# A change to a kernel

A Trainium2 kernel in raw Bass. Each change is traced through the code before it is run; then its result is given, and at the end why.

## The inputs

From the reference program:

~~~python
D_MODEL = 1024
BATCH = 1
SEQ = 512
DEPTH = 2
PLE_DIM = 256
HEAD_DIM = 64
CHUNK = 128
A_HEADS = 4
A_WIDTH = A_HEADS * HEAD_DIM
B_HEADS = 6
B_WIDTH = B_HEADS * HEAD_DIM
RET_THETA = 10000.0
C_HEADS = 6
C_KV_HEADS = 2
C_GROUP = C_HEADS // C_KV_HEADS
C_WIDTH = C_HEADS * HEAD_DIM
C_KV_WIDTH = C_KV_HEADS * HEAD_DIM
WINDOW = 128
ROPE_THETA = 500000.0
ROPE_DIM = HEAD_DIM // 4
MIX_WIDTH = A_WIDTH + B_WIDTH + C_WIDTH
IN_SIZES = (A_WIDTH, A_WIDTH, B_WIDTH, B_WIDTH, B_WIDTH, B_WIDTH, C_WIDTH, C_KV_WIDTH, C_KV_WIDTH)
IN_WIDTH = 2 * A_WIDTH + 4 * B_WIDTH + C_WIDTH + 2 * C_KV_WIDTH
D_FF = ((8 * D_MODEL + 3 * 256 - 1) // (3 * 256)) * 256
EPS = 1e-6
NEG_INF = -1e30
kernel_name = 'hymba_style_gmlp_retention_swa_hybrid'
_drawn_inputs = setup_inputs
def setup_inputs(seed: int = 0) -> dict:
    key = jax.random.key(seed)
    ks = jax.random.split(key, 19)
    f32 = jnp.float32
    def nrm(k, shape, scale):
        return jax.random.normal(k, shape, f32) * scale
    def gain(k, shape):
        return 1.0 + 0.1 * jax.random.normal(k, shape, f32)
    return {
        'x': nrm(ks[0], (BATCH, SEQ, D_MODEL), 1.0),
        'p': nrm(ks[1], (DEPTH, BATCH, SEQ, PLE_DIM), 1.0),
        'norm_mix_pre': gain(ks[2], (DEPTH, D_MODEL)),
        'w_in': nrm(ks[3], (DEPTH, D_MODEL, IN_WIDTH), D_MODEL ** -0.5),
        'gmlp_ln_w': gain(ks[4], (DEPTH, A_WIDTH)),
        'gmlp_ln_b': nrm(ks[5], (DEPTH, A_WIDTH), 0.02),
        'gmlp_ws': nrm(ks[6], (DEPTH, A_HEADS, CHUNK, CHUNK), CHUNK ** -0.5),
        'gmlp_bs': 1.0 + nrm(ks[7], (DEPTH, A_HEADS, CHUNK), 0.1),
        'ret_gn_w': gain(ks[8], (DEPTH, B_WIDTH)),
        'attn_sinks': nrm(ks[9], (DEPTH, C_HEADS), 0.5),
        'w_out': nrm(ks[10], (DEPTH, MIX_WIDTH, D_MODEL), MIX_WIDTH ** -0.5),
        'norm_mix_post': gain(ks[11], (DEPTH, D_MODEL)),
        'norm_ffn_pre': gain(ks[12], (DEPTH, D_MODEL)),
        'w_ffn_in': nrm(ks[13], (DEPTH, D_MODEL, 2 * D_FF), D_MODEL ** -0.5),
        'w_ffn_out': nrm(ks[14], (DEPTH, D_FF, D_MODEL), D_FF ** -0.5),
        'norm_ffn_post': gain(ks[15], (DEPTH, D_MODEL)),
        'w_ple_gate': nrm(ks[16], (DEPTH, D_MODEL, D_MODEL), D_MODEL ** -0.5),
        'w_ple_proj': nrm(ks[17], (DEPTH, PLE_DIM, D_MODEL), PLE_DIM ** -0.5),
        'ple_norm': gain(ks[18], (DEPTH, D_MODEL)),
    }
def setup_inputs(seed=0):
    import zlib
    import numpy as np
    out = dict(_drawn_inputs(seed))
    spreads = {}
    factors = {'gmlp_ln_b': 6.022, 'attn_sinks': 3.251}
    for name, (base, spread) in spreads.items():
        noise = np.random.default_rng([zlib.crc32(name.encode()), seed]).standard_normal(out[name].shape)
        drawn = base * np.exp(spread * noise) if base else spread * noise
        out[name] = jnp.asarray(drawn.astype(out[name].dtype))
    for name, factor in factors.items():
        out[name] = (out[name] * factor).astype(out[name].dtype)
    return out
~~~

## The kernel

This version passes the check below. Parts that the changes do not touch are left out, as marked.

~~~python
import numpy as np
import concourse.bass as bass
from concourse import mybir
F32 = mybir.dt.float32
F32R = mybir.dt.float32r
BF16 = mybir.dt.bfloat16
I32 = mybir.dt.int32
ALU = mybir.AluOpType
ACT = mybir.ActivationFunctionType
AX = mybir.AxisListType
P = 128
D = 1024
S = 512
TILES = S // P
KD = D // P
HD = 64
A_HEADS = 4
B_HEADS = 6
C_HEADS = 6
BW = B_HEADS * HD
AW = A_HEADS * HD
FF = 2816
FCH = FF // P
PLE = 256
EPS = 1e-6
NEG = -1e30
SLOTS = 3
PLAIN = 3
RAWS = 5
PIECE = 1024
GROUPS = {
# ... lines 32 to 39 left out
GNAMES = list(GROUPS)
def plan_strips():
    strips = []
    for g, (_, width) in GROUPS.items():
        n = 1 if width == 256 else 2
        strips += [("in", g, i) for i in range(n)]
    strips += [("out", None, i) for i in (3, 2, 1, 0)]
    strips += [("ffn", None, j) for j in range(FCH)]
    strips += [("fo", None, i) for i in range(FCH // 2)]
    strips += [("ple", None, 0)]
    strips += [("gate", None, i) for i in range(4)]
    return strips
STRIPS = plan_strips()
NS = len(STRIPS)
SIDX = {s: i for i, s in enumerate(STRIPS)}
F0 = SIDX[("ffn", None, 0)]
FO0 = SIDX[("fo", None, 0)]
FAST = range(PLAIN, FCH)
NF = len(FAST)
LAST = FCH - 1
def slot_of(g):
    layer, s = divmod(g, NS)
    return (layer * (NS - NF + 1) + (s if s < FO0 else s - NF + 1)) % SLOTS
def plan_products():
    order = []
    for j in FAST:
        order += [(1, j), (5, j), (6, j)]
        order += [(7, j - 1)] if j > PLAIN else []
        order += [(3, j), (2, j)]
        order += [(4, j - 1)] if j > PLAIN else []
    return order + [(7, LAST), (4, LAST)]
PRODUCTS = plan_products()
OPERANDS = ["A11", "A12", "S1", "S3", "A22", "S2", "S4"]
LEFT = {1: "A11", 2: "A12", 3: "S4", 4: "A22", 5: "S1", 6: "S2", 7: "S3"}
RIGHT = {1: (0, 0), 2: (1, 0), 3: (1, 1)}
USED_BY = {left: p for p, left in LEFT.items()}
COMBOS = ["S1", "S2", "S4", "S3"]
LOWS = ["A11", "S1", "S2", "S4"]
def plan_mixers():
    at = {}
    def put(u, *e):
        at.setdefault(u, []).append(e)
# ... lines 82 to 101 left out
    def add(*e, lay=None):
        ev.append((layer if lay is None else lay, e))
    def mm(strip, m, lay=None):
        add("mm", strip, m, lay=lay)
    def close(strip):
        add("conv", SIDX[strip] + SLOTS)
# ... lines 108 to 242 left out
ACT_EVAC = ["ckv", "cq", "bv", "a", "bg"]
DVE_EVAC = ["bk", "bq"]
POSTS = ["mix", "ffn", "ple"]
TSTAGES = ["mix", "ffn", "gate"]
# ... lines 247 to 249 left out
    def angles(half, theta):
        inv = (1.0 / (f(theta) ** (np.arange(half, dtype=f) / f(half)))).astype(f)
        a = (pos[:, None] * inv[None, :]).astype(f).reshape(TILES, P, half).transpose(1, 0, 2)
        return np.cos(a).astype(f).reshape(P, -1), np.sin(a).astype(f).reshape(P, -1)
# ... lines 254 to 264 left out
TABLE_COLS = {}
# ... lines 266 to 270 left out
TABLE_W = _at
def build_trunk(nc, depth, x_in, p_t, pre_mix, w_in, ln_w, ln_b, ws_t, bs_t, gn_w, sinks, w_out,
                post_mix, pre_ffn, w_ffn_in, w_ffn_out, post_ffn, w_gate, w_ple, ple_norm,
                table, later, out):
    KB = 1024
    BASE = (nc.sbuf_base + 31) // 32 * 32
    def place(name, shape, dt, kb):
        return nc.alloc_sbuf_tensor_at(name, shape, dt, offset=BASE + int(kb * KB))
    x = place("x", [P, TILES, D], F32, 0)
    h_hi = place("h_hi", [P, KD, S], F32R, 16)
    h_lo = place("h_lo", [P, KD, S], F32R, 32)
    T_hi = place("T_hi", [P, 4, 4, S // 2], F32R, 48)
    T_lo = place("T_lo", [P, 4, 4, S // 2], F32R, 64)
# ... lines 284 to 296 left out
    raw = [place(f"raw{i}", [P, PIECE], F32, (136, 140, 144, 212, 216)[i]) for i in range(RAWS)]
    w_hi = [place(f"w_hi{i}", [P, 2 * PIECE], F32R, 148 + 8 * i) for i in range(SLOTS)]
    w_lo = [place(f"w_lo{i}", [P, 2 * PIECE], F32R, 172 + 8 * i) for i in range(SLOTS)]
    post_w = place("post_w", [P, D], F32, 196)
    mix_col = place("mix_col", [P, KD], F32, 204.21875)
    tab = place("tab", [P, TABLE_W], F32, 200)
    later_m = place("later_m", [P, P], I32, 204.75)
# ... lines 304 to 308 left out
    silu_g = place("silu_g", [P, S], F32, 205.75)
    y_hi = place("y_hi", [P, KD, S], F32R, 48)
    still = place("still", [P, 512], BF16, 48)
    y_lo = place("y_lo", [P, KD, S], F32R, 64)
    bg = place("bg", [P, TILES, BW], F32, 80)
    bv = place("bv", [P, TILES, BW], F32, 86)
# ... lines 315 to 347 left out
    p_lo = place("p_lo", [P, 2, S], F32R, 76)
    sig = place("sig", [P, D], F32, 80)
    def T_(name):
        a, b = TABLE_COLS[name]
        return tab[:, a:b]
    tiny_at = [0]
    def small(n):
        a = tiny_at[0]
        tiny_at[0] += n
        return tiny[:, a:a + n]
# ... lines 358 to 382 left out
    banks = [nc.alloc_psum_tensor(f"bank{i}", [P, 512], F32) for i in range(8)]
    sems = {}
    def sem(name):
        sems[name] = nc.alloc_semaphore(name)
        return sems[name]
# ... lines 388 to 437 left out
    pt_copied0 = sem("pt_copied0")
    dv_ready = sem("dv_ready")
    swa_o = sem("swa_o")
    swa_yr = sem("swa_yr")
    ret_T = sem("ret_T")
    ret_kqT = sem("ret_kqT")
    ret_sc = sem("ret_sc")
    ret_scm = sem("ret_scm")
    ret_o = sem("ret_o")
    ret_kv = sem("ret_kv")
    ret_state = sem("ret_state")
    ret_oread = sem("ret_oread")
    ret_v = sem("ret_v")
    ret_r = sem("ret_r")
    ret_yr = sem("ret_yr")
    y_T = sem("y_T")
    y_hi_ready = sem("y_hi_ready")
    y_lo_ready = sem("y_lo_ready")
    ws_ready = sem("ws_ready")
    gm_v = sem("gm_v")
    gm_r = sem("gm_r")
    gm_vn = sem("gm_vn")
    gm_mix = sem("gm_mix")
    gm_ya = sem("gm_ya")
    silu_ready = sem("silu_ready")
    prod_ready = sem("prod_ready")
    h_raw_ready = sem("h_raw_ready")
    t_raw = sem("t_raw")
    t_hi = sem("t_hi")
    t_lo = sem("t_lo")
    st_mm = sem("st_mm")
    st_comb = sem("st_comb")
    st_hi = sem("st_hi")
    st_lo = sem("st_lo")
    st_one = sem("st_one")
    st_two = sem("st_two")
    st_five = sem("st_five")
    st_v = sem("st_v")
    st_c12 = sem("st_c12")
    st_c22 = sem("st_c22")
    st_silu1 = sem("st_silu1")
    st_silu2 = sem("st_silu2")
    st_mid1 = sem("st_mid1")
    st_mid2 = sem("st_mid2")
    mid_hi_ready = sem("mid_hi_ready")
    mid_lo_ready = sem("mid_lo_ready")
    p_hi_ready = sem("p_hi_ready")
    p_lo_ready = sem("p_lo_ready")
    sig_ready = sem("sig_ready")
    last_half = sem("last_half")
    last_sig = sem("last_sig")
    last_x = sem("last_x")
    pool_step = sem("pool_step")
    pool_init = sem("pool_init")
    dve_step = sem("dve_step")
    schedule = plan_schedule(depth)
    order_mm = {(layer, *e[1:]): i for i, (layer, e) in enumerate(
        [entry for entry in schedule if entry[1][0] == "mm"])}
    last_use = {layer * NS + SIDX[strip]: i for (layer, strip, _), i in order_mm.items()}
    order_yT = []
    for layer, e in schedule:
        if e[0] in ("swa_yT", "ret_yT", "gmlp_yT"):
            order_yT += [(layer, e)] * (2 if e[0] == "gmlp_yT" else 1)
    def y_count(layer, e):
        return len(order_yT) - order_yT[::-1].index((layer, e))
    order_T = [(layer, *e[1:]) for layer, e in schedule if e[0] == "T"]
    def t_count(layer, stage, m, half=1):
        return 2 * order_T.index((layer, stage, m)) + half + 1
    order_post = [(layer, *e[1:]) for layer, e in schedule if e[0] == "post"]
    def post_count(layer, stage, m):
        return order_post.index((layer, stage, m)) + 1
    def post_used(n):
        layer, stage, m = order_post[n - 1]
        if stage == "ple":
            return ple_ready, layer * TILES + m + 1
        return x_new, x_count(layer, stage, m)
    def x_count(layer, stage, m):
        return layer * 3 * TILES + TSTAGES.index(stage) * TILES + m + 1
    def pre_count(layer, stage, m):
        return layer * 2 * TILES + (TILES if stage == "ffn" else 0) + m + 1
    def xn_count(layer, m):
        return layer * TILES + m + 1
    def mm_count(layer, strip, m):
        return order_mm[(layer, strip, m)] + 1
    def used_count(g):
        return last_use[g] + 1
    def st_count(layer, p, j):
        return layer * len(PRODUCTS) + PRODUCTS.index((p, j)) + 1
    def nth(layer, j):
        return layer * NF + j - PLAIN + 1
    def freed(layer, name, j):
        if j - 2 in FAST:
            return st_mm, st_count(layer, USED_BY[name], j - 2)
        first = OPERANDS.index(name) < 4
        if j == PLAIN:
            return mm_done, used_count(layer * NS + F0)
        return mm_done, used_count(layer * NS + F0 + (1 if first else 2))
    def operand(layer, name, j, n=512):
        i = OPERANDS.index(name)
        g = layer * NS + F0
        if (j - PLAIN) % 2 == 0:
            slot = slot_of(g)
            three = (w_hi[slot], w_lo[slot], w_sum[slot]) if i < 4 else (ext_hi, ext_lo, ext_sum)
        else:
            slot = slot_of(g + (1 if i < 4 else 2))
            three = w_hi[slot], w_lo[slot], w_sum[slot]
        c = slice(i % 4 * 512, i % 4 * 512 + n)
        return [t[:, c] for t in three]
    def st_bank(p, j):
        return banks[{1: 0, 2: 0, 5: 2, 3: 2, 6: 4, 7: 4, 4: 4}[p] + j % 2]
    def mid_hi(k):
        if k < 4:
            half = (h_hi, h_lo)[k // 2]
            return half[:, k % 2 * 2:k % 2 * 2 + 2, S // 2:S]
        if k < 12:
            return (h_hi[:, k, :] if k < 8 else h_lo[:, k - 4, :]).rearrange("p (h t) -> p h t", h=2)
        return mid_T[:, k - 12, :].rearrange("p (h t) -> p h t", h=2)
    def mid_free(layer, k):
        if k < 4:
            return mm_done, used_count(layer * NS + F0 + PLAIN - 1)
        return st_mm, st_count(layer, 2, LAST) if k < 12 else st_count(layer, 4, LAST)
    def group_final(gname):
        n = 1 if GROUPS[gname][1] == 256 else 2
        return ("in", gname, n - 1)
    def evac(layer, gname, m):
        if gname in ACT_EVAC:
            return evac_act, layer * 4 * len(ACT_EVAC) + 4 * ACT_EVAC.index(gname) + m + 1
        return evac_dve, layer * 4 * len(DVE_EVAC) + 4 * DVE_EVAC.index(gname) + m + 1
    def pieces(g):
        layer, (kind, name, i) = g // NS, STRIPS[g % NS]
        def view(w, k0, kn, c0, cn):
            return w[layer, k0 * P:(k0 + kn) * P, c0:c0 + cn].rearrange("(k p) c -> p k c", p=P)
        if kind == "in":
            c0, width = GROUPS[name]
            kn = KD // (1 if width == 256 else 2)
            return [view(w_in, i * kn + j * kn // 2, kn // 2, c0, width) for j in range(2)]
        if kind == "ffn":
            return [view(w_ffn_in, 0, KD, j * FF + i * P, P) for j in range(2)]
        w = {"out": w_out, "fo": w_ffn_out, "gate": w_gate, "ple": w_ple}[kind]
        return [view(w, 2 * i + j, 1, 0, D) for j in range(2)]
    def piece_size(g):
        kind, name, _ = STRIPS[g % NS]
        return GROUPS[name][1] * (4 if GROUPS[name][1] == 256 else 2) if kind == "in" else PIECE
    QUARTERS = [slice(q * D // 4, (q + 1) * D // 4) for q in range(4)]
    def ends(layer, m):
        return layer == depth - 1 and m == TILES - 1
    def in_parts(g, j):
        kind, name, i = STRIPS[g % NS]
        n = piece_size(g)
        if kind == "out" and 2 <= 2 * i + j < 5:
            return [(slice(0, n), gn_col[:, 2 * i + j - 2:2 * i + j - 1])]
        if kind != "in":
            return [(slice(0, n), None)]
        width = GROUPS[name][1]
        kn = n // width
        k0 = (i * 2 + j) * kn
        return [(slice(k * width, (k + 1) * width), mix_col[:, k0 + k:k0 + k + 1]) for k in range(kn)]
    def swa_bank(c, g):
        return banks[4 + 2 * (c % 2) + g]
    def ret_y_bank(c):
        return banks[7] if c < TILES - 1 else banks[5]
    with nc.Block() as block:
        @block.sync
        def _(sp):
            def load_x(m):
                sp.dma_start(x[:, m, :], x_in[m * P:(m + 1) * P, :]).then_inc(x_loaded[m], 16)
            sp.dma_start(tab[:, 0:P], table[:, 0:P]).then_inc(ident_loaded, 16)
            sp.dma_start(x[:, 0, 0:512], x_in[0:P, 0:512]).then_inc(x_first, 16)
            sp.dma_start(x[:, 0, 512:D], x_in[0:P, 512:D]).then_inc(x_loaded[0], 16)
            sp.dma_start(mix_col[:], pre_mix[0]).then_inc(mix_col_loaded, 16)
            for g in range(depth * NS):
                layer, s = divmod(g, NS)
                if s == 3:
                    if layer:
                        sp.wait_ge(mm_done, used_count((layer - 1) * NS + SIDX[("gate", None, 0)]))
                        sp.wait_ge(x_new, x_count(layer - 1, "ffn", 3))
                    sp.dma_start(wsT[:], ws_t[layer]).then_inc(ws_loaded, 16)
                    sp.dma_start(bs, bs_t[layer]).then_inc(params_loaded, 16)
                    sp.dma_start(snk, sinks[layer:layer + 1, :].partition_broadcast(P)).then_inc(params_loaded, 16)
                    sp.dma_start(gn_col[:], gn_w[layer]).then_inc(params_loaded, 16)
                    sp.dma_start(lnw[:], ln_w[layer:layer + 1, :].partition_broadcast(P)).then_inc(params_loaded, 16)
                    sp.dma_start(lnb[:], ln_b[layer:layer + 1, :].partition_broadcast(P)).then_inc(params_loaded, 16)
                if s == SIDX[("ffn", None, 0)]:
                    sp.wait_ge(ret_o, (layer + 1) * TILES)
                    sp.dma_start(post_w[:], post_mix[layer:layer + 1, :].partition_broadcast(P)).then_inc(post_w_loaded, 16)
                    sp.dma_start(pre_w[:], pre_ffn[layer:layer + 1, :].partition_broadcast(P)).then_inc(pre_w_loaded, 16)
                if s == SIDX[("fo", None, 3)]:
                    sp.wait_ge(st_mid2, nth(layer, LAST))
                    sp.dma_start(post_w[:], post_ffn[layer:layer + 1, :].partition_broadcast(P)).then_inc(post_w_loaded, 16)
                if s == SIDX[("ple", None, 0)]:
                    sp.wait_ge(mm_done, used_count(layer * NS + SIDX[("fo", None, 5)]))
                    sp.dma_start(ple_w[:], ple_norm[layer:layer + 1, :].partition_broadcast(P)).then_inc(ple_w_loaded, 16)
                    if layer + 1 < depth:
                        sp.dma_start(mix_col[:], pre_mix[layer + 1]).then_inc(mix_col_loaded, 16)
                    sp.dma_start(p_raw[:], p_t[layer].rearrange("(k p) t -> p k t", p=P)).then_inc(p_loaded, 16)
                n = piece_size(g)
                for j, view in enumerate(pieces(g)):
                    q = 2 * g + j
                    if q >= RAWS:
# ... lines 637 to 650 left out
            for m in range(TILES - 1):
                sp.wait_ge(x_new, x_count(depth - 1, "gate", m))
                sp.dma_start(out[m * P:(m + 1) * P, :], x[:, m, :]).then_inc(stored, 16)
            for q, cols in enumerate(QUARTERS):
                sp.wait_ge(last_x, q + 1)
                sp.dma_start(out[S - P:S, cols], x[:, TILES - 1, cols]).then_inc(stored, 16)
            sp.wait_ge(stored, 16 * (TILES - 1 + len(QUARTERS)))
        @block.tensor
        def _(pe):
            def mm3(out_ap, a_hi, a_lo, b_hi, b_lo, start, stop):
                pe.matmul(out_ap, a_hi, b_hi, start=start, stop=False, skip_group_check=True)
                pe.matmul(out_ap, a_hi, b_lo, start=False, stop=False, skip_group_check=True)
                return pe.matmul(out_ap, a_lo, b_hi, start=False, stop=stop, skip_group_check=True)
            def ts(m):
                return slice(m * P, (m + 1) * P)
            def mm_in(layer, g, strip, m):
                _, name, i = strip
                width = GROUPS[name][1]
                n = 1 if width == 256 else 2
                kn = KD // n
                if i == 0:
                    gi = GNAMES.index(name)
                    if gi:
                        pe.wait_ge(*evac(layer, GNAMES[gi - 1], m))
                    else:
                        pe.wait_ge(h_lo_ready, t_count(layer, "mix", m, 0))
                hi = w_hi[slot_of(g)][:, 0:kn * width].rearrange("p (k c) -> p k c", k=kn)
                lo = w_lo[slot_of(g)][:, 0:kn * width].rearrange("p (k c) -> p k c", k=kn)
                for k in range(kn):
                    if g == 0 and m == 0 and k == 6:
                        transposes(0, "mix", 1)
                    if name == "ckv" and k == 4:
                        pe.wait_ge(h_lo_ready, t_count(layer, "mix", m))
                    if g == 0 and k % 4 < 3:
                        pe.wait_ge(first_lo, k - k // 4 + 1)
                    elif g == 0:
                        pe.wait_ge(lo_ready, k // 4 + 1)
                    elif k % (kn // 2) == 0:
                        pe.wait_ge(lo_ready, 2 * g + 1 + k // (kn // 2))
                    kk = i * kn + k
                    last = mm3(banks[m][:, 0:width], h_hi[:, kk, ts(m)], h_lo[:, kk, ts(m)],
                               hi[:, k, :], lo[:, k, :], kk == 0, kk == KD - 1)
                return last
            def mm_rows(a_hi, a_lo, k0, g, m, first, final):
                for k in range(2):
                    for half in range(2):
                        c = slice(k * D + half * 512, k * D + half * 512 + 512)
                        last = mm3(banks[2 * m + half][:, :], a_hi[:, k0 + k, ts(m)], a_lo[:, k0 + k, ts(m)],
                                   w_hi[slot_of(g)][:, c], w_lo[slot_of(g)][:, c],
                                   first and k == 0, final and k == 1)
                return last
            def mm_end(g):
                for half in range(2):
                    for k in range(2):
                        c = slice(k * D + half * 512, k * D + half * 512 + 512)
                        last = mm3(banks[2 * (TILES - 1) + half][:, :], h_hi[:, KD - 2 + k, ts(TILES - 1)],
                                   h_lo[:, KD - 2 + k, ts(TILES - 1)], w_hi[slot_of(g)][:, c], w_lo[slot_of(g)][:, c],
                                   False, k == 1)
                    if half == 0:
                        last.then_inc(last_half, 1)
                return last
            def mm_ffn(layer, g, strip, m):
                j = strip[2]
                cols = slice(0, S) if m is None else slice(m * S // 2, (m + 1) * S // 2)
                for part in range(2):
                    for k in range(KD):
                        c = slice(part * PIECE + k * P, part * PIECE + (k + 1) * P)
                        last = mm3(banks[2 * (j % 4) + part][:, cols], w_hi[slot_of(g)][:, c],
                                   w_lo[slot_of(g)][:, c], h_hi[:, k, cols], h_lo[:, k, cols],
                                   k == 0, k == KD - 1)
                return last
            def mm_fo(g, i, m):
                for k in range(2):
                    kk = 2 * i + k
                    t = slice(m % 2 * P, m % 2 * P + P)
                    for half in range(2):
                        c = slice(k * D + half * 512, k * D + half * 512 + 512)
                        last = mm3(banks[2 * m + half][:, :], mid_hi(kk)[:, m // 2, t], mid_lo[:, kk, ts(m)],
                                   w_hi[slot_of(g)][:, c], w_lo[slot_of(g)][:, c], kk == 0, kk == FCH - 1)
                return last
            def product(layer, p, j):
                n = nth(layer, j)
                g = layer * NS + F0 + j
                if p == 1:
                    if j >= PLAIN + 2:
                        pe.wait_ge(st_silu1, n - 2)
                    else:
                        pe.wait_ge(prod_ready, layer * PLAIN + 1)
                elif p == 5:
                    if j >= PLAIN + 2:
                        pe.wait_ge(st_silu2, n - 2)
                    else:
                        pe.wait_ge(prod_ready, layer * PLAIN + 2)
                elif p == 6:
                    if j >= PLAIN + 2:
                        pe.wait_ge(st_mid1, n - 2)
                    else:
                        pe.wait_ge(prod_ready, layer * PLAIN + 3)
                elif p == 3:
                    pe.wait_ge(st_five, n)
                elif p == 2:
                    pe.wait_ge(st_one, n)
                elif p == 7:
                    pe.wait_ge(st_c12, n)
                else:
                    pe.wait_ge(st_c22, n)
                if p == 7:
                    pe.wait_ge(lo_ready, 2 * g + 1)
                elif p == 4:
# ... lines 760 to 765 left out
                for k in range(4):
                    if p < 4:
                        a, b = RIGHT[p]
                        cols = slice(b * S // 2, (b + 1) * S // 2)
                        r_hi, r_lo = h_hi[:, 4 * a + k, cols], h_lo[:, 4 * a + k, cols]
                    else:
                        i = {5: 0, 6: 1, 7: 2, 4: 3}[p]
                        r_hi, r_lo = T_hi[:, i, k, :], T_lo[:, i, k, :]
                    c = slice(k * P, (k + 1) * P)
                    last = mm3(st_bank(p, j)[:, 0:256], hi[:, c], lo[:, c], r_hi, r_lo,
                               k == 0 and p in (1, 5, 6), k == 3)
                last.then_inc(st_mm, 1)
            def block_of(layer, strip, m):
# ... lines 779 to 811 left out
                else:
# ... lines 813 to 816 left out
                    else:
                        last = mm_rows(h_hi, h_lo, 2 * i, g, m, i == 0, i == 3)
                last.then_inc(mm_done, 1)
            def transposes(layer, stage, m):
# ... lines 821 to 839 left out
            def rows(g):
                return slice(HD * g, HD * (g + 1))
            def run_in(n):
                for _ in range(n):
                    pe.matmul(banks[7][:, :], still[:, 0:P], still[:, :], start=True, stop=True, skip_group_check=True)
# ... lines 845 to 847 left out
            for layer, e in schedule:
# ... lines 849 to 874 left out
                elif kind in ("swa_cur", "swa_prev"):
# ... lines 876 to 885 left out
                    for j in range(3):
                        for g in range(2):
                            last = pe.matmul(swa_bank(c, g)[:, j * P:(j + 1) * P],
                                             cT[rows(g), j, ts(c)], cT[rows(g), 3, ts(k0)],
                                             start=True, stop=True, skip_group_check=True)
                    last.then_inc(swa_cur if kind == "swa_cur" else swa_prev, 1)
# ... lines 892 to 898 left out
                elif kind == "swa_o":
# ... lines 900 to 904 left out
                    for hh in range(C_HEADS):
                        o = swa_bank(c, 0)[:, hh * (HD + 1):(hh + 1) * (HD + 1)]
                        g = hh // 3
                        if c:
                            pe.matmul(o, ptu[c % 2][:, hh, :], cv[:, c - 1, g, :], start=True, stop=False,
                                      skip_group_check=True)
                        last = pe.matmul(o, ptl[c % 2][:, hh, :], dv[:, c % 2, g, :] if c else cv[:, 0, g, :],
# ... lines 912 to 921 left out
                elif kind == "ret_T":
# ... lines 923 to 927 left out
                    else:
                        pe.wait_ge(y_lo_ready, y_count(layer, ("swa_yT", 2)))
                    for i, src in enumerate((bk, bq)):
                        for j in range(3):
                            last = pe.transpose(banks[4 + i][:, j * P:(j + 1) * P],
# ... lines 933 to 943 left out
                elif kind == "ret_o":
# ... lines 945 to 949 left out
                    for j in range(3):
                        if c:
                            pe.matmul(banks[4][:, j * P:(j + 1) * P], kqT[:, 1, j, :], state[:, j, :],
                                      start=True, stop=False, skip_group_check=True)
                        for g in range(2):
                            cols = slice(j * P + g * HD, j * P + (g + 1) * HD)
                            last = pe.matmul(banks[4][:, cols], scm[:, g, j, :], bv[:, c, cols],
                                             start=(c == 0), stop=True, skip_group_check=True)
                    last.then_inc(ret_o, 1)
# ... lines 959 to 993 left out
        def _(act):
            def y_split(layer, e, bank, dst):
                n = y_count(layer, e)
                act.wait_ge(y_T, n)
                act.activation(dst, bank, ACT.Copy).then_inc(y_hi_ready, 1)
            def conv(g, both=(0, 1)):
                if g >= depth * NS:
# ... lines 1001 to 1008 left out
                for j in both:
# ... lines 1010 to 1016 left out
                    if j == 0 and STRIPS[g % NS] == ("out", None, 2):
                        act.wait_ge(params_loaded, 16 * 5 * (g // NS + 1))
                    for i, (cols, col) in enumerate(in_parts(g, j)):
                        if q < 2 and i:
                            last.then_inc(first_hi, 1)
                        if q < 2 and i == 2:
                            act.wait_ge(raw_loaded[q], 16)
                        last = act.activation(w_hi[slot_of(g)][:, j * n + cols.start:j * n + cols.stop],
                                              raw[q % RAWS][:, cols], ACT.Copy,
                                              scale=1.0 if col is None else col)
                    last.then_inc(hi_ready, 1)
            squares = [0, 0]
            def after_squares():
                if squares[0]:
                    act.wait_ge(pre_sq, squares[0])
                if squares[1]:
                    act.wait_ge(post_sq, squares[1])
# ... lines 1034 to 1047 left out
            def split_T(layer, stage, m, halves=(0, 1)):
                for half in halves:
                    dst = h_hi[:, 4 * half:4 * half + 4, m * P:(m + 1) * P]
                    act.wait_ge(x_T, t_count(layer, stage, m, half))
                    src = banks[2 * m + half][:, :].rearrange("p (k t) -> p k t", k=4)
                    act.activation(dst, src, ACT.Copy).then_inc(h_hi_ready, 1)
            def hi_gate(layer, j):
                q = 2 * (layer * NS + F0 + j)
                act.wait_ge(raw_loaded[q % RAWS], 16 * (q // RAWS + 1))
                act.wait_ge(*freed(layer, "A12", j))
                act.activation(operand(layer, "A11", j, 2 * 512)[0], raw[q % RAWS][:, :],
                               ACT.Copy).then_inc(hi_ready, 1)
            def hi_up(layer, j):
                q = 2 * (layer * NS + F0 + j) + 1
                act.wait_ge(raw_loaded[q % RAWS], 16 * (q // RAWS + 1))
                act.wait_ge(*freed(layer, "A22", j))
                act.activation(operand(layer, "A22", j)[0], raw[q % RAWS][:, 512:1024],
                               ACT.Copy).then_inc(hi_ready, 1)
            def hi_combo(layer, name, j):
                act.wait_ge(st_comb, 4 * (nth(layer, j) - 1) + COMBOS.index(name) + 1)
                hi, _, whole = operand(layer, name, j)
                act.activation(hi, whole, ACT.Copy).then_inc(st_hi, 1)
            for layer, e in schedule:
# ... lines 1071 to 1126 left out
                        act.wait_ge(st_mid2, n - 1)
                    act.activation(silu_u[:], st_bank(3, j)[:, 0:256], ACT.Silu).then_inc(st_silu2, 1)
                    if j == LAST:
                        conv(layer * NS + FO0, (1,))
                    act.wait_ge(st_mm, st_count(layer, 2, j))
                    if j >= PLAIN + 2:
                        act.wait_ge(st_mid1, n - 2)
                    else:
                        act.wait_ge(prod_ready, (layer + 1) * PLAIN)
                    act.activation(silu_g[:, j % 2 * 256:j % 2 * 256 + 256], st_bank(2, j)[:, 0:256],
                                   ACT.Silu).then_inc(st_silu1, 1)
                elif kind == "split":
                    k = e[1]
                    if k < PLAIN:
                        act.wait_ge(prod_ready, layer * PLAIN + k + 1)
                    else:
                        act.wait_ge(st_mid1, nth(layer, k))
                        act.wait_ge(st_mid2, nth(layer, k))
                    act.wait_ge(*mid_free(layer, k))
                    act.activation(mid_hi(k), mid[:, k, :].rearrange("p (h t) -> p h t", h=2),
                                   ACT.Copy).then_inc(mid_hi_ready, 1)
                elif kind == "post":
                    _, stage, m = e
                    n = post_count(layer, stage, m)
                    spare = junk_f if stage == "ffn" else junk
                    strip = {"mix": ("out", None, 0), "ffn": ("fo", None, FCH // 2 - 1),
                             "ple": ("ple", None, 0)}[stage]
                    act.wait_ge(mm_done, mm_count(layer, strip, m))
                    if n > 2:
                        act.wait_ge(post_r, n - 2)
                    after_squares()
                    squares[1] += 2
                    act.activation(spare[:, 0:512], banks[2 * m][:, :], ACT.Square, scale=D ** -0.5,
                                   accum_out=ss_post[n % 2][:, 0:1]).then_inc(post_sq, 1)
                    act.activation(spare[:, 512:D], banks[2 * m + 1][:, :], ACT.Square, scale=D ** -0.5,
                                   accum_out=ss_post[n % 2][:, 1:2]).then_inc(post_sq, 1)
                    if stage == "ffn" and m == 0:
                        act.wait_ge(p_loaded, 16 * (layer + 1))
                        act.activation(p_hi[:], p_raw[:], ACT.Copy).then_inc(p_hi_ready, 1)
                elif kind == "pre":
                    pre(layer, e[1], e[2])
                elif kind == "gated":
                    m = e[1]
                    if not ends(layer, m):
                        act.wait_ge(mm_done, mm_count(layer, ("gate", None, 3), m))
                    if m or layer:
                        act.wait_ge(x_new, x_count(layer, "gate", m) - 1)
                    if ends(layer, m):
                        for q, cols in enumerate(QUARTERS):
                            if q == 0:
                                act.wait_ge(last_half, 1)
                            if q == 2:
                                act.wait_ge(mm_done, mm_count(layer, ("gate", None, 3), m))
                            act.activation(sig[:, cols], banks[2 * m + q // 2][:, (q % 2) * 256:(q % 2 + 1) * 256],
                                           ACT.Sigmoid).then_inc(last_sig, 1)
                        continue
                    act.activation(sig[:, 0:512], banks[2 * m][:, :], ACT.Sigmoid)
                    act.activation(sig[:, 512:D], banks[2 * m + 1][:, :], ACT.Sigmoid).then_inc(sig_ready, 1)
                elif kind == "mid":
                    j = e[1]
                    act.wait_ge(mm_done, mm_count(layer, ("ffn", None, j), 1))
                    if j or layer:
                        act.wait_ge(prod_ready, layer * PLAIN + j)
                    if j == 0:
                        act.wait_ge(gm_vn, (layer + 1) * TILES)
                    act.activation(silu_g[:], banks[2 * (j % 4)][:, :], ACT.Silu).then_inc(silu_ready, 1)
                elif kind == "swa_T":
                    c = e[1]
                    act.wait_ge(swa_T, layer * TILES + c + 1)
                    act.activation(cT[:, :, c * P:(c + 1) * P],
                                   banks[6 + c % 2][:, :].rearrange("p (k t) -> p k t", k=4),
                                   ACT.Copy).then_inc(swa_cT, 1)
                elif kind == "swa_cur":
                    c = e[1]
                    act.wait_ge(swa_cur, layer * TILES + c + 1)
                    if c >= 2:
                        act.wait_ge(y_T, y_count(layer, ("swa_yT", c - 2)))
                    for g in range(2):
                        last = act.activation(prob[c % 2][:, 3 * g:3 * g + 3, :],
                                              swa_bank(c, g)[:, 0:BW].rearrange("p (h t) -> p h t", h=3),
                                              ACT.Copy)
                    last.then_inc(swa_S, 1)
                elif kind == "swa_prev":
                    c = e[1]
                    act.wait_ge(swa_m, layer * TILES + c + 1)
                    for hh in range(C_HEADS):
                        act.activation(prob[c % 2][:, hh, :], prob[c % 2][:, hh, :], ACT.Exp, scale=HD ** -0.5,
                                       bias=negm[c % 2][:, hh:hh + 1])
                    act.activation(esink[c % 2], dsink[c % 2], ACT.Exp).then_inc(swa_exp, 1)
                elif kind == "swa_PT" and e[1]:
                    c = e[1]
                    act.wait_ge(swa_PT, layer * TILES + c + 1)
                    act.activation(ptu[c % 2][:, 3:6, :], swa_bank(c, 1)[:, 0:BW].rearrange("p (h t) -> p h t", h=3),
                                   ACT.Copy).then_inc(pt_copied1, 1)
                    act.wait_ge(pt_masked0, layer * TILES + c + 1)
                    act.activation(ptu[c % 2][:, 0:3, :], swa_bank(c, 0)[:, 0:BW].rearrange("p (h t) -> p h t", h=3),
                                   ACT.Copy).then_inc(pt_copied0, 1)
                elif kind == "swa_yT":
                    c = e[1]
                    y_split(layer, e, swa_bank(c, 1)[:, 0:BW].rearrange("p (k t) -> p k t", k=3),
                            y_hi[:, 5:8, c * P:(c + 1) * P])
                elif kind == "ret_T":
                    c = e[1]
# ... lines 1230 to 1280 left out
        def _(pool):
            steps = [0]
            def step(ins):
                steps[0] += 1
                ins.then_inc(pool_step, 1)
                pool.wait_ge(pool_step, steps[0])
# ... lines 1287 to 1290 left out
            def pre(layer, stage, m):
# ... lines 1292 to 1301 left out
                if stage == "mix":
                    h = slice(m * B_HEADS, (m + 1) * B_HEADS)
                    pool.wait_ge(pre_r, n)
                    if n == 1:
# ... lines 1306 to 1378 left out
        def _(dve):
            counts = {}
            def done(ins, signal):
                counts[signal.name] = counts.get(signal.name, 0) + 1
                ins.then_inc(signal, 1)
                return signal, counts[signal.name]
            def landed(token):
                if token:
                    dve.wait_ge(*token)
            def step(ins):
                landed(done(ins, dve_step))
            def heads(ap, n):
                return ap.rearrange("p (h d) -> p h d", h=n)
            def conv(g, both=(0, 1)):
# ... lines 1393 to 1395 left out
                for j in both:
                    q = 2 * g + j
                    if q >= 2:
                        dve.wait_ge(hi_ready, q + 1)
                    lo = w_lo[slot_of(g)][:, j * n:(j + 1) * n]
                    hi = w_hi[slot_of(g)][:, j * n:(j + 1) * n].bitcast(F32)
                    for i, (cols, col) in enumerate(in_parts(g, j)):
                        if q < 2 and i:
                            done(last, first_lo)
# ... lines 1405 to 1408 left out
                        if col is None:
                            last = dve.tensor_tensor(lo, raw[q % RAWS][:, cols], hi, ALU.subtract)
                        else:
                            last = dve.scalar_tensor_tensor(out=lo[:, cols], in0=raw[q % RAWS][:, cols],
                                                            scalar=col, in1=hi[:, cols],
                                                            op0=ALU.mult, op1=ALU.subtract)
                    done(last, lo_ready)
            def pre(layer, m):
                n = pre_count(layer, "ffn", m)
                dve.wait_ge(pre_r, n)
                if xn_count(layer, m) > 2:
                    lay, r = divmod(xn_count(layer, m) - 3, TILES)
                    dve.wait_ge(x_T, t_count(lay, "ffn", r))
                dve.wait_ge(pre_w_loaded, 16 * (layer + 1))
                done(dve.scalar_tensor_tensor(out=xn[(xn_count(layer, m) - 1) % 2][:], in0=x[:, m, :],
                                              scalar=r_pre[n % 2], in1=pre_w[:], op0=ALU.mult, op1=ALU.mult), xn_ready)
# ... lines 1425 to 1437 left out
            def rope_part(buf, n, m, signal):
                xr = heads(buf, n)[:, :, 0:16].rearrange("p h (s d) -> p h s d", s=2)
                ar = rope_a[:, 0:16 * n].rearrange("p (h s d) -> p h s d", h=n, s=2)
                br = rope_b[:, 0:16 * n].rearrange("p (h s d) -> p h s d", h=n, s=2)
                landed(spent.get("rope"))
                cos = T_("scos")[:, m * 8:(m + 1) * 8][:, None, None, :].to_broadcast([P, n, 2, 8])
                sin = T_("ssin")[:, m * 8:(m + 1) * 8][:, None, None, :].to_broadcast([P, n, 2, 8])
                dve.tensor_tensor(ar, xr, cos, ALU.mult)
                step(dve.tensor_tensor(br, xr, sin, ALU.mult))
                dve.tensor_tensor(xr[:, :, 0, :], ar[:, :, 0, :], br[:, :, 1, :], ALU.subtract)
                spent["rope"] = done(dve.tensor_tensor(xr[:, :, 1, :], ar[:, :, 1, :], br[:, :, 0, :], ALU.add), signal)
            def y_split(layer, e, bank, hi, lo):
                dve.wait_ge(y_hi_ready, y_count(layer, e))
                done(dve.tensor_tensor(lo, bank, hi.bitcast(F32), ALU.subtract), y_lo_ready)
            def mask3(ap):
                return ap[:, None, :].to_broadcast([P, 3, P])
# ... lines 1454 to 1456 left out
            def split_T(layer, stage, m, halves=(0, 1)):
                for half in halves:
                    src = banks[2 * m + half][:, :].rearrange("p (k t) -> p k t", k=4)
                    hi = h_hi[:, 4 * half:4 * half + 4, m * P:(m + 1) * P]
                    lo = h_lo[:, 4 * half:4 * half + 4, m * P:(m + 1) * P]
                    dve.wait_ge(h_hi_ready, t_count(layer, stage, m, half))
                    done(dve.tensor_tensor(lo, src, hi.bitcast(F32), ALU.subtract), h_lo_ready)
            combos = {}
            def differences(layer, p, part):
                cols = slice(p * P, (p + 1) * P)
                top, low = (banks[4 + 2 * p + i][:, :].rearrange("p (k t) -> p k t", k=4) for i in range(2))
                t1, t2, t3, t4 = (T_sum[:, i, :, cols] for i in range(4))
                if part:
                    landed(combos["T2"])
                    done(dve.tensor_tensor(t3, t2, h_raw[:, 0, :, cols], ALU.subtract), t_raw)
                    done(dve.tensor_tensor(t4, h_raw[:, 1, :, cols], t2, ALU.subtract), t_raw)
                    return
                dve.wait_ge(h_raw_ready, 4 * layer + 2 * p + 2)
                landed(done(dve.tensor_tensor(t1, top, h_raw[:, 0, :, cols], ALU.subtract), t_raw))
                combos["T2"] = done(dve.tensor_tensor(t2, low, t1, ALU.subtract), t_raw)
            def combo(layer, name, j):
# ... lines 1478 to 1492 left out
            def lo_combo(layer, name, j):
                dve.wait_ge(st_hi, 4 * (nth(layer, j) - 1) + COMBOS.index(name) + 1)
                if name in ("S1", "S2"):
                    landed(combos["S2" if name == "S1" else "S4"])
                hi, lo, whole = operand(layer, name, j)
                done(dve.tensor_tensor(lo, whole, hi.bitcast(F32), ALU.subtract),
                     lo_ready if name == "S3" else st_lo)
            def lo_gate(layer, j):
                q = 2 * (layer * NS + F0 + j)
                dve.wait_ge(hi_ready, q + (1 if j == PLAIN else 0))
                hi, lo, _ = operand(layer, "A11", j, 2 * 512)
                done(dve.tensor_tensor(lo, raw[q % RAWS][:, :], hi.bitcast(F32), ALU.subtract), st_lo)
            def lo_up(layer, j):
                q = 2 * (layer * NS + F0 + j) + 1
                dve.wait_ge(hi_ready, q + (2 if j < LAST else 1))
                hi, lo, _ = operand(layer, "A22", j)
                done(dve.tensor_tensor(lo, raw[q % RAWS][:, 512:1024], hi.bitcast(F32), ALU.subtract), lo_ready)
            def mid1(layer, j):
                dve.wait_ge(st_mm, st_count(layer, 4, j))
                dve.wait_ge(st_silu1, nth(layer, j))
                done(dve.tensor_tensor(mid[:, j, 0:256], silu_g[:, j % 2 * 256:j % 2 * 256 + 256],
                                       st_bank(4, j)[:, 0:256], ALU.mult), st_mid1)
            def c22(layer, j):
                dve.wait_ge(st_mm, st_count(layer, 7, j))
                dve.wait_ge(st_five, nth(layer, j))
                combos["C22"] = done(dve.tensor_tensor(five[j % 2][:], st_bank(7, j)[:, 0:256], five[j % 2][:],
                                                       ALU.add), st_c22)
            def mid2(layer, j):
                dve.wait_ge(st_silu2, nth(layer, j))
                landed(combos["C22"])
                done(dve.tensor_tensor(mid[:, j, 256:512], silu_u[:], five[j % 2][:], ALU.mult), st_mid2)
            for layer, e in schedule:
# ... lines 1525 to 1604 left out
                elif kind == "post":
# ... lines 1606 to 1616 left out
                    for half in range(2):
                        c = slice(half * 512, half * 512 + 512)
                        dst = ple_n[:, m, c] if stage == "ple" else upd[:, c]
                        last = dve.scalar_tensor_tensor(out=dst, in0=banks[2 * m + half][:, :],
# ... lines 1621 to 1634 left out
                elif kind == "gated":
                    m = e[1]
                    if ends(layer, m):
                        for q, cols in enumerate(QUARTERS):
                            dve.wait_ge(last_sig, q + 1)
                            step(dve.tensor_tensor(sig[:, cols], sig[:, cols], ple_n[:, m, cols], ALU.mult))
                            done(dve.tensor_tensor(x[:, m, cols], x[:, m, cols], sig[:, cols], ALU.add), last_x)
                        continue
                    dve.wait_ge(sig_ready, layer * TILES + m + 1)
                    dve.wait_ge(ple_ready, layer * TILES + m + 1)
                    step(dve.tensor_tensor(sig[:], sig[:], ple_n[:, m, :], ALU.mult))
                    done(dve.tensor_tensor(x[:, m, :], x[:, m, :], sig[:], ALU.add), x_new)
                elif kind == "mid":
                    j = e[1]
# ... lines 1649 to 1702 left out
                elif kind == "ret_o":
                    c = e[1]
                    if c < TILES - 1:
# ... lines 1706 to 1708 left out
                        landed(spent.get("state"))
                        for r in (slice(0, HD), slice(HD, P)):
                            st = state[r, :, r]
                            kv = banks[5][:, 0:BW].rearrange("p (j e) -> p j e", j=3)[r, :, r]
# ... lines 1713 to 1773 left out
_ORDER = ["x_in", "p_t", "pre_mix", "w_in", "ln_w", "ln_b", "ws_t", "bs_t", "gn_w", "sinks", "w_out",
          "post_mix", "pre_ffn", "w_ffn_in", "w_ffn_out", "post_ffn", "w_gate", "w_ple", "ple_norm",
          "table", "later"]
def kernel(x, p, norm_mix_pre, w_in, gmlp_ln_w, gmlp_ln_b, gmlp_ws, gmlp_bs, ret_gn_w, attn_sinks,
# ... lines 1778 to 1783 left out
    values = {
        "x_in": np.asarray(x)[0],
        "p_t": np.asarray(p)[:, 0].transpose(0, 2, 1),
        "pre_mix": np.asarray(norm_mix_pre).reshape(depth, KD, P).transpose(0, 2, 1), "pre_ffn": norm_ffn_pre,
        "w_in": w_in, "ln_w": gmlp_ln_w, "ln_b": gmlp_ln_b,
        "ws_t": np.asarray(gmlp_ws).transpose(0, 3, 1, 2),
# ... lines 1790 to 1794 left out
    }
    nc = bacc.Bacc("TRN2", target_bir_lowering=False, num_devices=1, dynamic_dma_scratch_size=1024)
    arrays, args = {}, []
    for name in _ORDER:
        a = np.ascontiguousarray(values[name])
        arrays[f"in_{name}"] = a
        args.append(nc.dram_tensor(f"in_{name}", a.shape, mybir.dt.from_np(a.dtype), kind="ExternalInput").ap())
    out = nc.dram_tensor("out", [S, D], F32, kind="ExternalOutput").ap()
# ... lines 1803 to 1806 left out
~~~

## The check

Each version is built for the chip and then run in the instruction-level simulator with its race detector on. The run must end, and the outputs must be finite and agree with the reference within bounds. A version can fail by a data race, a semaphore race, a deadlock, NaN or inf, wrong values, a read of memory that it has not written, or a refusal by the build. The simulator fills memory that was never written with NaN and refuses most reads of bytes that still belong to an earlier tile.

## Change 1, to the kernel above

~~~diff
--- before.py
+++ after.py
@@ -484,7 +484,7 @@
     p_hi_ready = sem("p_hi_ready")
     p_lo_ready = sem("p_lo_ready")
     sig_ready = sem("sig_ready")
-    last_half = sem("last_half")
+    last_quarter = sem("last_quarter")
     last_sig = sem("last_sig")
     last_x = sem("last_x")
     pool_step = sem("pool_step")
@@ -578,7 +578,9 @@
     def piece_size(g):
         kind, name, _ = STRIPS[g % NS]
         return GROUPS[name][1] * (4 if GROUPS[name][1] == 256 else 2) if kind == "in" else PIECE
-    QUARTERS = [slice(q * D // 4, (q + 1) * D // 4) for q in range(4)]
+    QUARTERS = [slice(q * D // 4, (q + 1) * D // 4) for q in (0, 2, 1, 3)]
+    def last_bank(q):
+        return banks[2 * (TILES - 1) + q % 2][:, q // 2 * 256:q // 2 * 256 + 256]
     def ends(layer, m):
         return layer == depth - 1 and m == TILES - 1
     def in_parts(g, j):
@@ -700,14 +702,15 @@
                                    first and k == 0, final and k == 1)
                 return last
             def mm_end(g):
-                for half in range(2):
+                for q, cols in enumerate(QUARTERS):
+                    if q >= 2:
+                        pe.wait_ge(last_sig, q - 1)
                     for k in range(2):
-                        c = slice(k * D + half * 512, k * D + half * 512 + 512)
-                        last = mm3(banks[2 * (TILES - 1) + half][:, :], h_hi[:, KD - 2 + k, ts(TILES - 1)],
-                                   h_lo[:, KD - 2 + k, ts(TILES - 1)], w_hi[slot_of(g)][:, c], w_lo[slot_of(g)][:, c],
-                                   False, k == 1)
-                    if half == 0:
-                        last.then_inc(last_half, 1)
+                        c = slice(k * D + cols.start, k * D + cols.stop)
+                        last = mm3(last_bank(q), h_hi[:, KD - 2 + k, ts(TILES - 1)], h_lo[:, KD - 2 + k, ts(TILES - 1)],
+                                   w_hi[slot_of(g)][:, c], w_lo[slot_of(g)][:, c], False, k == 1)
+                    if q < 3:
+                        last.then_inc(last_quarter, 1)
                 return last
             def mm_ffn(layer, g, strip, m):
                 j = strip[2]
@@ -1173,11 +1176,11 @@
                         act.wait_ge(x_new, x_count(layer, "gate", m) - 1)
                     if ends(layer, m):
                         for q, cols in enumerate(QUARTERS):
-                            if q == 0:
-                                act.wait_ge(last_half, 1)
-                            if q == 2:
+                            if q < 3:
+                                act.wait_ge(last_quarter, q + 1)
+                            else:
                                 act.wait_ge(mm_done, mm_count(layer, ("gate", None, 3), m))
-                            act.activation(sig[:, cols], banks[2 * m + q // 2][:, (q % 2) * 256:(q % 2 + 1) * 256],
+                            act.activation(sig[:, cols], last_bank(q),
                                            ACT.Sigmoid).then_inc(last_sig, 1)
                         continue
                     act.activation(sig[:, 0:512], banks[2 * m][:, :], ACT.Sigmoid)
~~~

### Trace

1. The diff, hunk by hunk.
- Semaphore `last_half` becomes `last_quarter`.
- `QUARTERS` is reordered through `(0, 2, 1, 3)`, and a new `last_bank(q)` maps to `banks[6 + q % 2]`, columns `q // 2 * 256` onward.
- `mm_end` goes from two 512-column halves to four 256-column quarters. It waits on `last_sig` for q = 2 and 3, and increments `last_quarter` for q = 0, 1, 2.
- The ACT branch of `gated` under `ends` waits for `last_quarter` q+1 (q < 3) or `mm_done` (q = 3), then reads `last_bank(q)` into `sig[:, cols]`.
- The DVE and SP users of `QUARTERS` are not edited, but inherit the new order.

2. Column mapping. `QUARTERS` is now [0:256], [512:768], [256:512], [768:1024]. With TILES = 4, `last_bank` gives bank 6 [0:256], bank 7 [0:256], bank 6 [256:512] and bank 7 [256:512]. Earlier strips go through `mm_rows`, which puts D columns 0..511 in `banks[2 * m]` = bank 6 and 512..1023 in bank 7. D column 512 is bank 7 column 0 and D column 256 is bank 6 column 256. All four pairs agree.

3. Weight slices. `c = slice(k * D + cols.start, k * D + cols.stop)` gives, for k = 0: 0:256, 512:768, 256:512, 768:1024. For k = 1 these are offset by 1024, ending at 2048, the width of `w_hi` (2 * PIECE). The output is 256 wide and so is the moving operand. The stationary operand is still `h_hi[:, 6 + k, ts(3)]`, 128 columns. An F32R moving operand 256 wide already occurs in `product`. The output stays inside one bank.

4. Coverage. The old code did 2 halves x 2 k x 3 matmuls of 512 columns, and the new one does 4 x 2 x 3 of 256. Each output column still receives six contributions in the same order: k = 0 hi·hi, hi·lo, lo·hi, then k = 1. Values are unchanged.

5. Do accumulation flags break when bank 6 is stopped at q = 0 and resumed at q = 2? In `mm_end` the start argument is False throughout, so no matmul clears `has_written`. The Trainium skill's PSUM page says the stop flag has no observable effect and that bits stay set until the next `first_mm`. The bits of columns 256:512 were set by the earlier full-width strips, so q = 2 adds. The group check is off through `skip_group_check=True`. Reading a bank and then resuming accumulation in it also occurs in `st_bank`: product 7 ends with stop, `c22` reads bank 4 + j%2, and product 4 continues there with start False after `st_c22`. The question closes.

6. Bank collisions, the main risk, since two quarters now share a bank with a read between them.
- PE q0 writes bank 6 and raises `last_quarter` to 1. ACT q0 waits for 1 and reads bank 6. PE q1 meanwhile writes bank 7: a different bank.
- PE q2 writes bank 6. It first executes `pe.wait_ge(last_sig, 1)`. `last_sig` reaches 1 only on completion of ACT q0, the sole earlier reader of bank 6 in this phase.
- ACT q1 waits for `last_quarter` 2 and reads bank 7 while PE q2 writes bank 6: different banks.
- PE q3 writes bank 7 after `pe.wait_ge(last_sig, 2)`, so ACT q1 is complete. ACT q2 waits for `last_quarter` 3 and reads bank 6 while PE q3 writes bank 7.
- ACT q3 reads bank 7 after `mm_done`, when PE q3 has finished.
No pair meets on one bank.

7. Could ACT q0 run before the matmuls it needs? Its wait is met by the increment attached to the last q0 matmul (k = 1, lo·hi). MATMULs complete in program order, so the previous strips and all six q0 matmuls have landed. Likewise `last_quarter` 2 and 3 come only from q1 and q2.

8. Semaphore counts. `last_quarter` has one incrementer, PE, with values 1, 2, 3. The q = 3 matmul gets no `last_quarter` increment; it is returned, and the caller's `last.then_inc(mm_done, 1)` attaches to it. Each matmul carries one increment. `last_sig` is incremented only by ACT, 1 to 4, and waited on by PE (1, 2) and by DVE (`last_sig, q + 1`). ACT is strict FIFO, so value q+1 means quarters 0..q are done. Nothing clears either semaphore. No wait can be met by a different increment.

9. Deadlock: PE now waits on ACT inside its last block. ACT q0 needs `x_new` at `x_count(layer, "gate", 3) - 1`, i.e. tile 2's update, plus `last_quarter` 1. Tile 2's update on DVE needs `sig_ready` from ACT's gated 2, which needs `mm_done` at `mm_count(gate 3, 2)`, and `ple_ready`. Is anything on ACT or DVE before their gated-3 event dependent on the `mm_done` of gate 3, tile 3? The printed ACT waits for gated tiles 0..2 use their own `mm_count`, and a post of stage `ple` waits on the `ple` strip, which precedes the gate strips in STRIPS. A conversion past the end has the guard `if g >= depth * NS:`. The order itself lies in `plan_schedule` and `tail`, partly left out. On the printed lines the cycle would need ACT to wait for PE's final `mm_done` before q0; in the gated branch that wait comes only at q = 3, after `last_sig` 1 and 2 have been issued. The chain is PE q0 → ACT q0 → PE q2, PE q1 → ACT q1 → PE q3 → ACT q3: acyclic.

10. Does the operand wait cover the new order? The `lo_ready` wait in front of `mm_end` is in left-out lines. The old first half already read both k = 0 and k = 1 weights, from both pieces, before any other wait; the new q0 reads subsets of those same columns. q1 reads columns 512:768, in the same pieces (piece j is `view(w, 2 * i + j, 1, 0, D)`, a whole row block). No piece is needed earlier than before relative to the call.

11. `sig`, `x` and output. ACT writes `sig[:, cols]` for quarter q; DVE waits `last_sig, q + 1`, multiplies the same `cols` by `ple_n[:, m, cols]` with a `step` wait, then adds into `x[:, m, cols]` and raises `last_x`. SP waits `last_x, q + 1` and stores `out[S - P:S, cols]` from the same list. The four slices partition 0..1023, so every output column is stored once, and `stored` still totals 16 * (3 + 4). ACT's overwrite of `sig` is held by the `x_new` wait until tile 2's add is done. Later ACT quarters write columns disjoint from those DVE is using.

12. Names. `last_half` has no remaining printed use: both printed uses are in changed hunks. `last_bank` is defined before the block and visible to PE and ACT. The semaphore count is unchanged and no memory is added. ACT reading fp32 PSUM at column 256 is an aligned read.

13. Weighing. No certain fault emerges. The riskiest new access is PE's q2 write into bank 6 beside ACT's q0 read, closed by `pe.wait_ge(last_sig, q - 1)` with q = 2; its twin in bank 7 is closed with q = 3. A remaining small doubt is the unprinted schedule around gated 3, where a new PE wait could meet a hidden dependency. The forecast is that the version passes.

Verdict before the run: it passes the check (chance of passing: 94 in 100).

### Result

The version passed the check.

## Why change 1 passed

A near version failed with a data race:

~~~text
PsumBankConflict: PSUM bank conflict (core 0): Activation READ(bank6) and the earlier PE WRITE(bank6) both use PSUM bank 6, partitions 0-31, and nothing orders them: the earlier instruction is PE instruction #7737 and engine Activation is only synchronized with PE instructions through #7731.
Prior Instruction I-9688 :  PE Matmult out=[dt.float32@bank6_set+256:[[512, 128], [1, 256]]] in=[dt.float32r@w_hi1_76_set+1280:[[2048, 128], [1, 256]], dt.float32r@h_lo_51_set+3968:[[4096, 128], [1, 128]]] start_tensor_calc=False stop_tensor_calc=True tile_size=(128, 128) tile_position=(0, 0)  update:S[last_quarter]++1
[cut]
~~~

From that version to this one:

~~~diff
--- before.py
+++ after.py
@@ -579,5 +579,7 @@
         kind, name, _ = STRIPS[g % NS]
         return GROUPS[name][1] * (4 if GROUPS[name][1] == 256 else 2) if kind == "in" else PIECE
-    QUARTERS = [slice(q * D // 4, (q + 1) * D // 4) for q in range(4)]
+    QUARTERS = [slice(q * D // 4, (q + 1) * D // 4) for q in (0, 2, 1, 3)]
+    def last_bank(q):
+        return banks[2 * (TILES - 1) + q % 2][:, q // 2 * 256:q // 2 * 256 + 256]
     def ends(layer, m):
         return layer == depth - 1 and m == TILES - 1
@@ -702,8 +704,9 @@
             def mm_end(g):
                 for q, cols in enumerate(QUARTERS):
-                    bank = banks[2 * (TILES - 1) + q // 2][:, q % 2 * 256:q % 2 * 256 + 256]
+                    if q >= 2:
+                        pe.wait_ge(last_sig, q - 1)
                     for k in range(2):
                         c = slice(k * D + cols.start, k * D + cols.stop)
-                        last = mm3(bank, h_hi[:, KD - 2 + k, ts(TILES - 1)], h_lo[:, KD - 2 + k, ts(TILES - 1)],
+                        last = mm3(last_bank(q), h_hi[:, KD - 2 + k, ts(TILES - 1)], h_lo[:, KD - 2 + k, ts(TILES - 1)],
                                    w_hi[slot_of(g)][:, c], w_lo[slot_of(g)][:, c], False, k == 1)
                     if q < 3:
@@ -1178,5 +1181,5 @@
                             else:
                                 act.wait_ge(mm_done, mm_count(layer, ("gate", None, 3), m))
-                            act.activation(sig[:, cols], banks[2 * m + q // 2][:, (q % 2) * 256:(q % 2 + 1) * 256],
+                            act.activation(sig[:, cols], last_bank(q),
                                            ACT.Sigmoid).then_inc(last_sig, 1)
                         continue
~~~

The easiest break is PE resuming a bank that ACT is still reading: each of banks 6 and 7 now receives two 256-column quarters with a Sigmoid read in between.

In the near version `QUARTERS` ran in column order, so q0 and q1 both lay in bank 6 and PE did not wait. The message names a PE write to `bank6_set+256` with weights at +1280 (k = 1, column 256) and `last_quarter` incremented. That is q1's last matmul, #7737. Activation was synchronized only through #7731, six matmuls earlier, which fits q0's last. The read is therefore likely q0's; its columns are not printed.

Two edits remove this. The order `(0, 2, 1, 3)` with `last_bank` puts q1 in bank 7, so ACT reads bank 6 while PE writes bank 7. `pe.wait_ge(last_sig, q - 1)` then holds q2 until ACT's q0 read of bank 6 is complete, and q3 until its q1 read of bank 7 is.

The deciding rule, from the message and the Trainium skill's PSUM page, is that two engines' accesses to one bank and quadrant need ordering even at disjoint columns. The kernel before the change met it with whole halves: ACT waited for `last_half` while PE moved to bank 7.

On a chip. No chip run of this version is shown, and a pass in the simulator leaves that open.

The trace in hindsight. The forecast was right. Step 6 decided it: it pairs every ACT read with the PE write that can overlap it and closes q2 and q3 with the `last_sig` waits of 1 and 2. Step 5 rightly showed that resuming the bank keeps accumulating. Step 9 left the hidden event order around gated 3 open, since the body of `plan_schedule` is mostly left out and the `tail` it names is printed nowhere; the run ended, which settles that doubt for the simulator. Step 10 rested on left-out lines for the `lo_ready` wait, but its comparison with the old first half holds.

To carry over. When a final PSUM block is split so that another engine reads one part while PE writes the next, check by bank and quadrant, not by column: consecutive parts on the same quadrants need different banks, and each return to a bank and quadrant needs a wait on the reader's completion.
